# A change to a kernel

A Trainium2 kernel in Tile. Each change is traced through the code before it is run; then its result is given, and at the end why.

## The inputs

From the reference program:

~~~python
D_MODEL = 1024
BATCH = 1
SEQ = 256
DEPTH = 2
N_A_LAYERS = DEPTH // 2
N_B_LAYERS = DEPTH - N_A_LAYERS
N_META = 16
EPS = 1e-6
NEG_INF = -1e30
D_FF = 2816
GLA_HEADS = 4
GLA_DK = D_MODEL // 2 // GLA_HEADS
GLA_DV = D_MODEL // GLA_HEADS
GLA_QK = GLA_HEADS * GLA_DK
GLA_V = GLA_HEADS * GLA_DV
GLA_RANK = 16
GLA_TAU = 16.0
GLA_IN = 2 * GLA_QK + 2 * GLA_V + GLA_RANK
CHUNK = 64
N_Q_HEADS = 16
N_KV_HEADS = 4
HEAD_DIM = 64
GROUP = N_Q_HEADS // N_KV_HEADS
WINDOW = 128
ROT_DIM = HEAD_DIM // 4
ROPE_THETA = 500000.0
DEPTH_2 = 1
HG_HEADS = 4
HG_DK = 128
HG_DV = 128
HG_KEY_WIDTH = HG_HEADS * HG_DK
HG_WIDTH = HG_HEADS * HG_DV
HG_CHUNK = 64
MB_HEADS = 8
MB_DH = 64
MB_WIDTH = MB_HEADS * MB_DH
MB_BLOCK = 256
MB_TOPK = 3
MB_QCHUNK = 16
REL_BUCKETS = 32
REL_MAX_DIST = 128
N_GROUPS = 4
EXPERTS_PER_GROUP = 8
N_EXPERTS = N_GROUPS * EXPERTS_PER_GROUP
TOP_K = 2
EXPERT_HIDDEN = 512
MOE_BLOCK = 128
DN_ALPHA = (2.0 * DEPTH_2) ** 0.25
DN_BETA = (8.0 * DEPTH_2) ** -0.25
def setup_inputs(seed=0):
    out = dict(first_inputs(seed))
    for name, value in second_inputs(seed + 1).items():
        if name != "x":
            out[name + "_2"] = value
    return out
def setup_inputs(seed=0):
    import zlib
    import numpy as np
    out = dict(_drawn_inputs(seed))
    spreads = {}
    factors = {'gla_norm': 2.706,
     'kv_norm': 3.182,
     'swa_sinks': 8.0,
     'b_in_2': 8.0,
     'lb_logits_2': 7.995,
     'hg_norm_g_2': 3.565,
     'rel_bias_2': 3.22,
     'b_group_2': 38.335,
     'b_expert_2': 24.197,
     'ln2_b_2': 2.809}
    for name, (base, spread) in spreads.items():
        noise = np.random.default_rng([zlib.crc32(name.encode()), seed]).standard_normal(out[name].shape)
        drawn = base * np.exp(spread * noise) if base else spread * noise
        out[name] = __import__('jax').numpy.asarray(drawn.astype(out[name].dtype))
    for name, factor in factors.items():
        out[name] = (out[name] * factor).astype(out[name].dtype)
    return out
~~~

## The kernel

This version passes the check below. Parts that the changes do not touch are left out, as marked.

~~~python
import math
from contextlib import ExitStack, contextmanager
import numpy as np
import concourse.bass as bass
import concourse.tile as tile
from concourse import mybir
F32 = mybir.dt.float32
F32R = mybir.dt.float32r
AF = mybir.ActivationFunctionType
ALU = mybir.AluOpType
AX = mybir.AxisListType.X
PSUM = bass.MemoryType.PSUM
P = 128
D = 1024
KT = D // P
NM = 16
S = 256
L = NM + S
DFF = 2816
NF = DFF // P
EPS = 1e-6
CH = 2048
HALF = 1024
NEG = -1e30
NE = 32
CAP = 64
ALPHA = 2.0 ** 0.25
CUTS = ((0, NM), (NM, P), (NM + P, P))
NATIVE_GU = (5,)
NATIVE_DN = ()
RAW2 = 6
XQ = 12
GATHER = {
    (0, 5): (0,), (0, 6): (1,), (1, 5): (2,), (2, 5): (3,),
    (3, 4): (4,), (3, 5): (5,), (3, 6): (6,), (3, 7): (7,),
}
class Weights:
    def __init__(self, raw, n):
        self.raw, self.n, self.parts = raw, n, {}
    def __call__(self, c, n):
        hi, lo = self.parts[c // HALF]
        c %= HALF
        return hi[:, c : c + n], lo[:, c : c + n]
class Net:
    def __init__(self, nc, tc, A, ctx):
        self.nc, self.tc, self.A, self.ctx = nc, tc, A, ctx
        self.V, self.TT = nc.vector, nc.vector.tensor_tensor
        self.stt, self.act = nc.vector.scalar_tensor_tensor, nc.scalar.activation
        self.mmul = nc.tensor.matmul
        self.c = {}
        pool = lambda name, bufs: ctx.enter_context(tc.tile_pool(name=name, bufs=bufs))
        self.const = pool("const", 1)
        self.raw = pool("raw", 5)
        self.whl = pool("whl", 4)
        self.yp = pool("yp", 1)
        self.rings, self.pairs, self.turn, self.half = [self.raw], [self.whl], 0, 0
    @contextmanager
    def dense_pools(self):
        with ExitStack() as st:
            pool = lambda **k: st.enter_context(self.tc.tile_pool(**k))
            self.xp = pool(name="xp", bufs=1)
            self.h = self.xp.tile([P, KT, L], F32, name="h")
            self.tmp = pool(name="tmp", bufs=2)
            self.pmm = pool(name="pmm", bufs=5, space=PSUM)
            self.pax = pool(name="pax", bufs=3, space=PSUM)
            self.xh = self.xp.tile([P, KT, L], F32R, name="xh")
            self.xl = self.xp.tile([P, KT, L], F32R, name="xl")
            yield
    def consts(self, pool, names):
        for k in names:
            ap = self.A[k]
            shape = list(ap.shape)
            if k.startswith("mask_b"):
                n = shape[1] * shape[2]
                raw = self.raw.tile([P, CH], F32, tag="raw", name="raw_mask")[:, :n]
                self.nc.gpsimd.dma_start(raw, ap)
                t = pool.tile(shape, mybir.dt.uint8, name="c_" + k)
                self.V.tensor_copy(t, raw.rearrange("p (l t) -> p l t", t=P))
            else:
                t = pool.tile(shape, F32, name="c_" + k)
                self.nc.gpsimd.dma_start(t, ap)
            self.c[k] = t
    def mm(self, name="mm"):
        return self.pmm.tile([P, 512], F32, tag="mm", name=name)
    def ax(self, name="ax"):
        return self.pax.tile([P, 512], F32, tag="ax", name=name)
    def t(self, n, bufs=7):
        return self.tmp.tile([P, L], F32, tag="t", name="t", bufs=bufs)[:, :n]
    def work(self, n, tag):
        return self.tmp.tile([P, L], F32, tag=tag, name=tag)[:, :n]
    def ln_exp(self, after):
        with self.tc.issue_after(after.ins):
            self.nc.scalar.preload_act_table_set("natural_log_exp_and_others")
    def split(self, hi, lo, src):
        self.nc.scalar.copy(hi, src)
        self.TT(lo, src, hi.bitcast(F32), op=ALU.subtract)
    def load(self, ap, n=CH, start=True):
        ring = self.rings[self.turn % len(self.rings)]
        self.turn += 1
        raw = ring.tile([P, CH], F32, tag="raw", name="raw")
        if start:
            self.nc.sync.dma_start(raw[:, :n], ap)
        return Weights(raw, n)
    def split_weights(self, w, native=()):
        for i, c in enumerate(range(0, w.n, HALF)):
            if i in native:
                continue
            e = min(HALF, w.n - c)
            ring = self.pairs[self.half % len(self.pairs)]
            self.half += 1
            hi = ring.tile([P, HALF], F32R, tag="whi", name="whi")
            lo = ring.tile([P, HALF], F32R, tag="wlo", name="wlo")
            self.split(hi[:, :e], lo[:, :e], w.raw[:, c : c + e])
            w.parts[i] = (hi, lo)
        return w
    def weights(self, ap, n, native=()):
        return self.split_weights(self.load(ap, n), native)
    def mm3(self, ps, w, x, start, stop):
        self.mmul(ps, w[0], x[0], start=start, stop=False)
        self.mmul(ps, w[0], x[1], start=False, stop=False)
        self.mmul(ps, w[1], x[0], start=False, stop=stop)
    def rstd(self, parts, T, n, eps_tile, tag="rstd"):
        ps = self.ax("ps_sum")[:, :T]
# ... lines 124 to 126 left out
        self.act(s, ps, AF.Ln, bias=eps_tile, scale=1.0 / n)
# ... lines 128 to 136 left out
    def square(self, src, T):
        sq = self.t(T)
        self.act(sq, src, AF.Square)
        return sq
    def add_sq(self, acc, src, T, first):
        if first:
            self.act(acc, src, AF.Square)
        else:
            sq = self.square(src, T)
            self.TT(acc, acc, sq, op=ALU.add)
    def linear(self, get, nk, ntile, x, T, evac, lead=False, first=None):
        ps = {}
        def step(w, i, m, k):
            if k == 0:
                ps[m] = self.mm()[:, :T]
            xk = (x[0][:, k, :T], x[1][:, k, :T])
            self.mm3(ps[m], w((k * 2 + i) * P, P), xk, k == 0, k == nk - 1)
            if k == nk - 1:
                if first and m == 0:
                    first()
                evac(m, ps[m])
        c = 0
        if lead:
            ws = [get(0), get(1)]
            for k in range(nk):
                for m in range(4):
                    step(ws[m // 2], m % 2, m, k)
            c = 2
        for c in range(c, ntile // 2):
# ... lines 166 to 184 left out
    def split_x(self, j, k, T):
        src = self.h[:, k, L - T :]
        hi, lo = self.xh[:, k, :T], self.xl[:, k, :T]
        if j is None:
            self.split(hi, lo, src)
            return
        g = self.gains[:, j, k : k + 1]
        self.act(hi, src, AF.Copy, scale=g)
        self.stt(lo, src, g, hi.bitcast(F32), op0=ALU.mult, op1=ALU.subtract)
    def sum_sq(self, T):
        acc = self.work(T, "acc")
        for k in range(KT):
            self.add_sq(acc, self.h[:, k, L - T :], T, k == 0)
        return acc
    def rstd_h(self, T, tag="rstd"):
        return self.rstd([self.sum_sq(T)], T, D, self.eps6, tag)
    def enter(self, j, T):
        for k in range(KT):
            self.split_x(j, k, T)
    def out_proj(self, W, nk, x, T, j, half, nxt, nT, lead=False):
        y = self.y
        acc = self.work(T, "acc")
        last = []
        def evac(m, ps):
            if m < KT - 1:
                self.add_sq(acc, ps, T, m == 0)
            else:
                last.append(self.square(ps, T))
            ins = self.nc.scalar.copy(y[:, m, :T], ps)
            if m == KT - 3:
                self.ln_exp(ins)
# ... lines 216 to 218 left out
        else:
            nh = W.shape[0] // KT
            kk = nk // nh
            for m in range(KT):
# ... lines 223 to 229 left out
                evac(m, ps)
        r = self.rstd([acc] + last, T, D, self.eps6, tag="rstd2")
        gains = self.half_gains if half else self.gains
        for k in range(KT):
# ... lines 234 to 238 left out
    def ffn(self, T, layer, which, nxt, nT, r=None, between=None):
# ... lines 240 to 243 left out
        R = [r]
        def first():
            R[0] = self.rstd_h(T) if r is None else r
        with self.tc.tile_pool(name="ffn", bufs=1) as fp:
            fhi = fp.tile([P, NF, T], F32R, name="fhi")
            flo = fp.tile([P, NF, T], F32R, name="flo")
# ... lines 250 to 263 left out
            def get(c):
                if idx == 0 and c < 2:
                    return self.split_weights(self.early[c])
                return self.weights(A["w_ffn_in"][idx, c], CH)
# ... lines 268 to 273 left out
    def by_token(self, v, vM, vA, c0):
        pv = self.ax("pv")
        for n, (t0, tn) in enumerate(CUTS):
            self.nc.tensor.transpose(
                pv[:tn, n * P : n * P + P], v[:, t0 : t0 + tn], self.c["ident"]
            )
        self.nc.scalar.copy(vM[:, c0 : c0 + P], pv[:NM, :P])
        self.V.tensor_copy(
            vA[:, :, c0 : c0 + P], pv[:, P : 3 * P].rearrange("p (n c) -> p n c", n=2)
        )
    def gla(self):
# ... lines 285 to 287 left out
        R = []
        with self.tc.tile_pool(name="gla", bufs=1) as gp:
            sr = gp.tile([P, 8, T], F32, name="sr")
            for hd in range(4):
                qk = gp.tile([P, 2, T], F32, tag="qk", name="qk", bufs=2)
                vM = gp.tile([NM, 256], F32, tag="vM", name="vM", bufs=2)
                vA = gp.tile([P, 2, 256], F32, tag="vA", name="vA", bufs=2)
                def evac(m, ps):
                    if m < 2:
                        self.TT(qk[:, m], ps, R[0], op=ALU.mult)
                    else:
                        v = self.t(T)
                        self.TT(v, ps, R[0], op=ALU.mult)
                        self.by_token(v, vM, vA, (m - 2) * P)
# ... lines 302 to 307 left out
            def evac_r(m, ps):
                t = self.t(T)
                self.TT(t, ps, R[0], op=ALU.mult)
                self.act(sr[:, m], t, AF.Silu)
# ... lines 312 to 318 left out
    def gla_decay(self, gp, x, r):
        T = L
        wlr = self.raw.tile([P, CH], F32, tag="raw", name="wlr")[:, : KT * NM]
        self.nc.sync.dma_start(wlr, self.A["gla_w_lr"])
        lh = gp.tile([P, KT * NM], F32R, name="lh")
        ll = gp.tile([P, KT * NM], F32R, name="ll")
        self.split(lh, ll, wlr)
        ps = self.mm()[:NM, :T]
# ... lines 327 to 330 left out
        lr = gp.tile([NM + 1, T], F32, name="lr")
# ... lines 332 to 334 left out
        for n, (t0, tn) in enumerate(CUTS):
            z = self.ax("z")[:tn]
            self.mmul(z, lr[:, t0 : t0 + tn], self.c["gla_gate"], start=True, stop=True)
            a = gp.tile([P, 512], F32, tag="gabs", name="gabs", bufs=2)[:tn]
# ... lines 339 to 341 left out
            g = gp.tile([P, 512], F32, name=f"gk{n}")[:tn]
# ... lines 343 to 345 left out
    def gla_head(self, gp, hd, q, k, vM, vA, gk, ot):
        T, TT, stt, mmul, V = L, self.TT, self.stt, self.mmul, self.V
        hs = slice(hd * P, hd * P + P)
        w = lambda n, name: gp.tile([P, n], F32, tag=name, name=name, bufs=2)
# ... lines 350 to 359 left out
        def ex(o, i, c, s):
            bias = (ref if s < 0 else neg)[:, c : c + 1]
            self.act(o, i, AF.Exp, bias=bias, scale=s)
# ... lines 363 to 380 left out
        pm = self.ax("pm")[:NM, :T]
# ... lines 382 to 387 left out
        at, am = w(3 * P, "gat"), w(T, "gam")[:NM]
# ... lines 389 to 411 left out
    def rope(self, dsts, src, T, cos, sin):
        ps = self.ax("ps_rope")[:, :T]
        self.mmul(ps, self.c["rot"], src, start=True, stop=True)
        a = self.t(T)
        self.TT(a, ps, sin, op=ALU.mult)
        b = self.t(T)
        self.TT(b, src, cos, op=ALU.mult)
        for rows, dst in dsts:
            self.TT(dst, a[rows], b[rows], op=ALU.add)
    def shared_kv(self):
        T = L
        self.kz = self.blk.tile([P, 2, 2, L], F32, name="kz")
        self.vA = self.blk.tile([P, 2, 2 * P], F32, name="kvA")
        self.vM = self.blk.tile([NM, 2 * P], F32, name="kvM")
        self.nc.gpsimd.memset(self.kz, 0.0)
        R = []
        def evac(m, ps):
            t = self.t(T)
            self.TT(t, ps, R[0], op=ALU.mult)
            if m < 2:
                halves = [(slice(0, 64), 0), (slice(64, P), 1)]
                dst = [(rows, self.kz[rows, m, z]) for rows, z in halves]
                self.rope(dst, t, T, self.c["cos"], self.c["sin"])
            else:
                self.by_token(t, self.vM, self.vA, (m - 2) * P)
        get = lambda c: self.weights(self.A["w_kv"][c], CH)
        first = lambda: R.append(self.rstd_h(T))
        self.linear(get, KT, 4, (self.xh, self.xl), T, evac, lead=True, first=first)
        return R[0]
    def swa(self):
        nc, A, T = self.nc, self.A, S
        x = (self.xh, self.xl)
        R = []
        with self.tc.tile_pool(name="swa", bufs=1) as sp:
            q = sp.tile([P, 8, T], F32, name="sq")
            oh = sp.tile([P, 8, T], F32R, name="oh")
            ol = sp.tile([P, 8, T], F32R, name="ol")
# ... lines 449 to 451 left out
            def attend(u):
                self.swa_values(sp, po, oh, ol, *u)
            for p2 in range(2):
                def evac(m, ps):
                    t = self.t(T)
                    self.TT(t, ps, R[0], op=ALU.mult)
                    dst = [(slice(0, P), q[:, p2 * 4 + m])]
                    self.rope(dst, t, T, self.c["cos_q"], self.c["sin_q"])
# ... lines 460 to 468 left out
    def swa_scores(self, sp, q, p2, n, jj):
        nk = NM + (n + 1) * P
        mask = self.c["mask_swa%d" % n]
        s = sp.tile([P, 2, 2, L], F32, tag="ss", name="ss", bufs=3)
        st = sp.tile([P, 4, 4], F32, tag="sst", name="sst", bufs=3)
# ... lines 474 to 521 left out
    def swa_values(self, sp, po, oh, ol, p2, n, jj, s):
# ... lines 523 to 525 left out
        for i, (k0, kn) in enumerate(cuts):
# ... lines 527 to 533 left out
            st = sp.tile([P, 512], F32, tag="st", name="st", bufs=3)
# ... lines 535 to 549 left out
    def first_block(self):
        with self.tc.tile_pool(name="blk1", bufs=1) as self.blk:
# ... lines 552 to 563 left out
    def second_block_consts(self):
        self.consts(self.blk, [
            "b_in", "lb", "hg_norm",
        ])
        self.consts(self.attc, ["b_tok", "flip", "mask_b2"])
        self.consts(self.const, ["w_router", "b_router", "descend", "before", "iota"])
        lv = self.raw.tile([P, CH], F32, tag="raw", name="lv")[:, : 9 * P]
        self.nc.gpsimd.dma_start(lv, self.A["levels"])
        self.c["levels"] = self.attc.tile([P, 9 * P], F32R, name="levels")
        self.nc.scalar.copy(self.c["levels"], lv)
        self.wr = self.rel_bias_tiles()
    def rel_bias_tiles(self):
        nc = self.nc
        rb = self.attc.tile([33, 8], F32, name="rb")
        nc.vector.memset(rb, NEG)
        nc.gpsimd.dma_start(rb[:32], self.A["rel_bias"])
        hot = self.raw.tile([P, CH], F32, tag="raw", name="hot")[:33, :384]
        nc.gpsimd.dma_start(hot, self.A["buckets"])
        ps = self.ax("ps_rb")[:8, :384]
        nc.tensor.matmul(ps, rb, hot, start=True, stop=True)
        val = self.raw.tile([P, CH], F32, tag="raw", name="val")[:8, :384]
        nc.vector.tensor_copy(val, ps)
        scr = self.dram.tile([8, 384], F32, name="rb_scr")
        nc.gpsimd.dma_start(scr, val)
        wr = self.attc.tile([P, CH], F32, name="wr")
# ... lines 589 to 591 left out
    def rel_bias_flip(self, wr):
        nc = self.nc
        self.wt = self.attc.tile([P, 8, 256], F32, name="wt")
        wt = self.wt.rearrange("p h c -> p (h c)")
        for i in range(4):
            sl = slice(i * 512, i * 512 + 512)
            pf = self.ax("pf")
            nc.tensor.matmul(pf, self.c["flip"], wr[:, sl], start=True, stop=True)
            nc.vector.tensor_copy(wt[:, sl], pf)
    def lower_bound(self):
        V, TT, C = self.V, self.TT, self.c
        new = lambda n, name: self.blk.tile([P] + n, F32, name=name)
# ... lines 604 to 614 left out
    def mixers(self, right):
        nc, A, T = self.nc, self.A, S
        V, TT, stt, act, mmul = self.V, self.TT, self.stt, self.act, self.mmul
        C = self.c
        x = (self.xh, self.xl)
        bias = C["b_in"]
        nbias = self.blk.tile([P, 4], F32, name="nbias")
        V.tensor_scalar(nbias, bias[:, 4:8], -1.0, None, op0=ALU.mult)
        lb, oml = self.lower_bound()
        with self.tc.tile_pool(name="mix", bufs=1) as mp:
            def t_(n, name, dt=F32, tag=None):
                return mp.tile([P] + n, dt, tag=tag or name, name=name)
# ... lines 627 to 632 left out
            def silu(dst, src, b):
                s = self.t(T)
                act(s, src, AF.Sigmoid, bias=b)
                stt(dst, src, b, s, op0=ALU.add, op1=ALU.mult)
# ... lines 637 to 662 left out
            def lin(m0, m1, lead=False):
                get = lambda c: self.weights(A["w_in_2"][m0 // 2 + c], CH)
                ev = lambda m, ps: evac(m0 + m, ps)
                self.linear(get, KT, m1 - m0, x, T, ev, lead)
            def tok(dst, j):
                bb = C["b_tok"][:, j * 512 : j * 512 + 512]
                ev = lambda n, ps: TT(dst[:, n], ps, bb, op=ALU.add)
                self.linear_tok(A["w_tok_2"][j], x, ev)
            lin(4, 8, lead=True)
            lin(0, 4)
            ap = right.enter_context(self.tc.tile_pool(name="att", bufs=1, side="right"))
            at = ap.tile([P, 4, 3, P], F32, name="hat")
# ... lines 675 to 690 left out
            raw2 = self.tc.tile_pool(name="raw2", bufs=RAW2, side="right")
# ... lines 692 to 721 left out
            def product(w, n, kk):
                ts = slice(n * P, n * P + P)
                for j in range(2):
                    wh, wl = w(kk % 2 * D + j * 512, 512)
                    mmul(z[n][j], ch[:, kk, ts], wh, start=kk == 0, stop=False)
                    mmul(z[n][j], cl[:, kk, ts], wh, start=False, stop=False)
                    mmul(z[n][j], ch[:, kk, ts], wl, start=False, stop=kk == KT - 1)
# ... lines 729 to 742 left out
    def hgrn_scores(self, mp, at, hp, q, k, lfh, lfl):
        T = S
        V, TT, mmul, C = self.V, self.TT, self.mmul, self.c
        LV = C["levels"]
        hs = slice(2 * hp, 2 * hp + 2)
        for lv in range(9):
            if lv % 2 == 0 and lv < 8:
                exps = mp.tile([P, 2, 2, T], F32, tag="hex", name="hex", bufs=3)
# ... lines 751 to 796 left out
    def hgrn_out(self, at, vi, sg, o, oh, ol):
        T = S
# ... lines 799 to 814 left out
    def moba(self, mp, q, k, v, oh, ol):
        T = S
        V, mmul = self.V, self.mmul
        cols = (slice(0, P), slice(P, 3 * P))
        def scores(hd):
            hp, rows = hd // 2, slice(hd % 2 * 64, hd % 2 * 64 + 64)
            ps = self.ax("pms")
            both = mp.tile([P, 2, 512], F32, tag="hex", name="ms", bufs=3)
            s = both[:, 0, : 3 * P]
            st = mp.tile([P, 4], F32, tag="mst", name="mst", bufs=3)
# ... lines 825 to 843 left out
            for n, cs in enumerate(cols):
                V.tensor_scalar(s[:, cs], s[:, cs], st[:, 2 + n : 3 + n], None, op0=ALU.mult)
            return s, both[:, 1, : 3 * P]
        po = {}
        def values(hd, s, pT):
            hp, rows = hd // 2, slice(hd % 2 * 64, hd % 2 * 64 + 64)
            if hd % 2 == 0:
                po[0] = self.mm("pmo")[:, :T]
            pt = self.ax("pmt")[:, : 3 * P]
            for i in range(3):
                sl = slice(i * P, i * P + P)
                self.nc.tensor.transpose(pt[:, sl], s[:, sl], self.c["ident"])
            self.nc.scalar.copy(pT, pt)
            vs = slice(hd * 64, hd * 64 + 64)
            mmul(po[0][rows], v[:, 0, vs], pT[:, : 2 * P], start=True, stop=False)
            mmul(po[0][rows, P:], v[:, 1, vs], pT[:, 2 * P :], start=False, stop=True)
            if hd % 2:
                self.split(oh[:, hp], ol[:, hp], po[0])
        s = scores(0)
        for hd in range(8):
            nxt = scores(hd + 1) if hd < 7 else None
            values(hd, *s)
            s = nxt
    def layer_stats(self, pool, src):
        bs = pool.tile([P, 2, 6], F32, tag="bs", name="bs", bufs=2)
        for j in range(2):
            self.V.bn_stats(bs[:, j], src[j])
        mv = pool.tile([P, 2], F32, tag="mv", name="mv", bufs=2)
        self.V.bn_aggr(mv, bs)
        sd = pool.tile([P, 1], F32, tag="sd", name="sd", bufs=2)
        self.act(sd, mv[:, 1:2], AF.Sqrt, bias=self.eps5)
        self.V.reciprocal(sd, sd)
        return mv[:, 0:1], sd
    def normalise(self, dst, src, mean, r, g, b):
        self.stt(dst, src, mean, g, op0=ALU.subtract, op1=ALU.mult)
        self.stt(dst, dst, r, b, op0=ALU.mult, op1=ALU.add)
    def layer_norm_route(self, z, ln1):
        xt = self.yp.tile([P, 2, D], F32, tag="y", name="xt")
        xf = self.h
        with self.tc.tile_pool(name="rt", bufs=1, side="right") as rt:
# ... lines 884 to 904 left out
    def route(self, rt, pl):
# ... lines 906 to 908 left out
        C = self.c
        t_ = lambda n, name: rt.tile([P, 2] + n, F32, name=name)
# ... lines 911 to 915 left out
        def first_max(src, n, name):
            m = t_([1], name + "m")
            V.reduce_max(m, src, axis=AX)
            oh = t_([n], name + "o")
            TT(oh, src, bc(m, n), op=ALU.is_ge)
            i = t_([1], name + "i")
            order = C["descend"][:, :n].rearrange("p (o n) -> p o n", o=1)
            TT(oh, oh, order.broadcast_to([P, 2, n]), op=ALU.mult)
            V.reduce_max(i, oh, axis=AX)
            TT(oh, oh, bc(i, n), op=ALU.is_ge)
            return m, oh
# ... lines 927 to 939 left out
        small = lambda name, shape, dt=F32: self.const.tile([P] + shape, dt, name=name)
        rank, wgt = small("rank", [2, 32]), small("wgt", [2, 32])
        mmul = nc.tensor.matmul
# ... lines 943 to 955 left out
        )
        ts_(rank, rank, -1.0, None, op0=ALU.add)
        cm = rt.tile([P, 1], F32, name="cm")
        V.reduce_max(cm, pr[:, 64:96], axis=AX)
# ... lines 960 to 978 left out
    def pm(self, name):
        return self.pm_pool.tile([P, 512], F32, tag="pm", name=name)
    def moe(self, xt, rank, wgt, ci, out):
        nc, tc = self.nc, self.tc
        with ExitStack() as st:
            pool = lambda **k: st.enter_context(tc.tile_pool(reuse_waits="tile", **k))
            mo = pool(name="moe", bufs=1)
            self.rings, self.turn = [self.raw2] * RAW2 + [self.raw] * 5, 0
            self.pairs, self.half = [self.whl] * 4, 0
            pacc = pool(name="pacc", bufs=1, space=PSUM)
            self.pgu = pool(name="pgu", bufs=2, space=PSUM)
            self.pm_pool = pool(name="pm", bufs=2, space=PSUM)
            xth = mo.tile([P, 2, D], F32R, name="xth")
            xtl = mo.tile([P, 2, D], F32R, name="xtl")
            ln2 = mo.tile([P, 2, D], F32, name="ln2")
            nc.gpsimd.dma_start(ln2, self.A["ln2"])
            acc = [
                [pacc.tile([P, 512], F32, name=f"acc{n}{j}") for j in range(2)]
                for n in range(2)
            ]
            ml = dict(name="ml", bufs=1, reuse_waits="tile")
            ET = mybir.EngineType
            engines = {ET.PE, ET.Activation, ET.DVE}
            with tc.tile_pool(**ml) as ml, tc.manual_schedule(engines=engines):
                self.experts(ml, xt, xth, xtl, rank, wgt, acc)
            rv = nc.values_load(ci[0:1, 0:1])
            with tc.If(rv > CAP):
                self.overflow(xth, xtl, rank, wgt, acc)
            self.layer_norm_out(ln2, acc, out)
    def experts(self, ml, xt, xth, xtl, rank, wgt, acc):
        nc, A, C = self.nc, self.A, self.c
        V, TT, stt, mmul, act = self.V, self.TT, self.stt, self.mmul, self.act
        tile_ = lambda shape, tag, bufs=1, dt=F32: ml.tile(
# ... lines 1012 to 1015 left out
        sch, scl = (ml.tile([P, P], F32R, name=name) for name in ("sch", "scl"))
        self.split(sch, scl, self.scaled)
        fold = ml.tile([P, CAP], F32, name="fold")
        TT(fold, C["ident"][:, :CAP], C["ident"][:, CAP:], op=ALU.add)
        pieces = []
        for e in range(NE + 1):
            if e < NE:
                pieces += [("gu", e, k) for k in range(KT)]
            if e:
# ... lines 1025 to 1027 left out
        def loads():
            ring = len(self.rings)
            while len(chunks) < nchunk and (
                len(chunks) < ring or left[len(chunks) - ring] == 0
            ):
                kind, e, k = pieces[2 * len(chunks)]
                src = A["w_gu"] if kind == "gu" else A["w_dn"]
                chunks.append(self.load(src[e, k // 2]))
        def native(i):
            kind, _, k = pieces[i]
            return k in (NATIVE_GU if kind == "gu" else NATIVE_DN)
        def splits():
            while done["split"] < len(pieces) and done["live"] < len(self.pairs):
                i = done["split"]
                done["split"] += 1
                if native(i):
                    continue
                ring = self.pairs[self.half % len(self.pairs)]
                self.half += 1
                hi = ring.tile([P, HALF], F32R, tag="whi", name="whi")
                lo = ring.tile([P, HALF], F32R, tag="wlo", name="wlo")
                w = chunks[i // 2]
                self.split(hi, lo, w.raw[:, i % 2 * D : i % 2 * D + D])
                w.parts[i % 2] = (hi, lo)
                done["live"] += 1
                left[i // 2] -= 1
                loads()
        def product(i, pss, xs, first, last):
            w = chunks[i // 2]
            for j in range(2):
                sl = slice(j * 512, j * 512 + 512)
                if native(i):
                    wj = w.raw[:, i % 2 * D + j * 512 : i % 2 * D + j * 512 + 512]
                    mmul(pss[j], xs.bitcast(F32), wj, start=first, stop=last)
                else:
                    hi, lo = w.parts[i % 2]
                    mmul(pss[j], xs, hi[:, sl], start=first, stop=False)
                    mmul(pss[j], xs, lo[:, sl], start=False, stop=last)
            if native(i):
                left[i // 2] -= 1
            else:
                done["live"] -= 1
            loads()
            splits()
        G, xq = {}, {}
        def one_hot(q):
            es = slice(4 * q, 4 * q + 4)
            G[q] = tile_([P, 2, 4, 2, CAP], "G", 2, F32R)
            io = C["iota"].rearrange("p (o c) -> p o c", o=1).broadcast_to([P, 4, CAP])
            for z in range(2):
                for n in range(2):
                    col = rank[:, n, es].rearrange("p (e o) -> p e o", o=1)
                    col = col.broadcast_to([P, 4, CAP])
                    TT(G[q][:, n, :, z], io, col, op=ALU.is_equal)
        def gather(q, k):
            ps = self.pm("pg")
            for z, src in enumerate((xth, xtl)):
                for n in range(2):
                    pz = ps[:, z * 256 : z * 256 + 256]
                    xk = src[:, n, k * P : k * P + P]
                    mmul(pz, xk, G[q][:, n, :, 0], start=n == 0, stop=n == 1)
            return ps
        def gathered(q, k, ps, copy):
            xq[q, k] = tile_([P, 4, 2, CAP], "xq", XQ, F32R)
            copy(xq[q, k], ps.rearrange("p (z e c) -> p e z c", z=2, e=4))
        def gate_up(i, e, k, pss):
            xs = xq[e // 4, k][:, e % 4].rearrange("p z c -> p (z c)")
            product(i, pss, xs, k == 0, k == KT - 1)
        def copy_sums(pss):
            gs = tile_([P, 2, 512], "gs")
            for j in range(2):
                nc.scalar.copy(gs[:, j], pss[j])
            return gs
        def turn(gs):
            ps = self.pm("pht")
            for j in range(2):
                for k in range(4):
                    po = ps[:, (4 * j + k) * CAP : (4 * j + k + 1) * CAP]
                    mmul(po, gs[:, j, k * P : k * P + P], fold, start=True, stop=True)
            return ps
        def hidden(ps):
            sl = tile_([P, 4 * CAP], "sl")
            act(sl, ps[:, : 4 * CAP], AF.Silu)
            hid = tile_([P, 4 * CAP], "hid")
            TT(hid, sl, ps[:, 4 * CAP :], op=ALU.mult)
            return hid
        def hidden_split(hid):
            hT = tile_([P, 4, 2, CAP], "hT", 1, F32R)
            hv = hid.rearrange("p (k c) -> p k c", k=4)
            self.split(hT[:, :, 0], hT[:, :, 1], hv)
            return hT
        def slots(e):
            ps = self.pm("psT")
            ge = [
                G[e // 4][:, n, e % 4].rearrange("p z c -> p (z c)").bitcast(F32)
                for n in range(2)
            ]
            for n in range(2):
                nc.tensor.transpose(ps[:, n * P : n * P + P], ge[n], C["ident"])
            pw = ps[:, 2 * P : 2 * P + 1]
            for n in range(2):
                mmul(pw, ge[n], wgt[:, n, e : e + 1], start=n == 0, stop=n == 1)
            return ps
        def slots_copy(ps):
            sT = tile_([P, 2 * P], "sT", 1, F32R)
            nc.scalar.copy(sT, ps[:, : 2 * P])
            ws = tile_([P, 1], "ws")
            V.tensor_copy(ws, ps[:, 2 * P : 2 * P + 1])
            return sT, ws
        def down(i, k, py, hT):
            product(i, py, hT[:, k].rearrange("p z c -> p (z c)"), k == 0, k == 3)
        def weighted(py, ws):
            y = self.yp.tile([P, 2, 2, 512], F32R, tag="y", name="ye")
            for j in range(2):
                act(y[:, 0, j], py[j], AF.Copy, scale=ws)
                yh = y[:, 0, j].bitcast(F32)
                stt(y[:, 1, j], py[j], ws, yh, op0=ALU.mult, op1=ALU.subtract)
            return y
        def scatter(e, sT, y):
            for n in range(2):
                for j in range(2):
                    for z in range(2):
                        mmul(
                            acc[n][j],
                            sT[:, n * P : n * P + P],
                            y[:, z, j],
                            start=False,
                            stop=e == NE - 1 and z == 1,
                        )
        loads()
        splits()
        one_hot(0)
        for n in range(2):
            for j in range(2):
                cs = slice(j * 512, j * 512 + 512)
                for i, (s, x) in enumerate(((sch, xth), (sch, xtl), (scl, xth))):
                    mmul(acc[n][j], s, x[:, n, cs], start=i == 0, stop=False)
        pend = {}
        for k in range(2):
            pend[k] = gather(0, k)
        gs = sT = ws = y = None
        i = 0
        for e in range(-1, NE):
            nxt = e + 1
            q, x = divmod(nxt, 4)
            if nxt < NE:
                pss = [self.pgu.tile([P, 512], F32, tag="gu", name="gu") for _ in range(2)]
            for k in range(KT):
                if e < 0:
                    gathered(0, k, pend.pop(k), V.tensor_copy if k % 2 else nc.scalar.copy)
                if nxt < NE:
                    gate_up(i, nxt, k, pss)
                    i += 1
                if e < 0 and k + 2 < KT:
                    pend[k + 2] = gather(0, k + 2)
                for gq, gk, ps in pend.pop("gather", ()):
                    gathered(gq, gk, ps, nc.scalar.copy)
                if k == 3 and x == 0 and q + 1 < NE // 4:
                    one_hot(q + 1)
                if e >= 0:
                    if k == 1:
                        ph = turn(gs)
                    elif k == 2:
                        hid = hidden(ph)
                        if e:
                            scatter(e - 1, sT, y)
                    elif k == 3:
                        hT = hidden_split(hid)
                        pT = slots(e)
                    elif k == 4:
                        sT, ws = slots_copy(pT)
                if q + 1 < NE // 4:
                    for gk in GATHER.get((x, k), ()):
                        pend.setdefault("gather", []).append((q + 1, gk, gather(q + 1, gk)))
            for gq, gk, ps in pend.pop("gather", ()):
                gathered(gq, gk, ps, nc.scalar.copy)
            if nxt < NE:
                gs = copy_sums(pss)
            if e >= 0:
                py = [self.pm("py") for _ in range(2)]
                for k in range(4):
                    down(i, k, py, hT)
                    i += 1
                y = weighted(py, ws)
        scatter(NE - 1, sT, y)
    def layer_norm_out(self, ln2, acc, out):
        with self.tc.tile_pool(name="ln", bufs=1) as ln:
            for n in range(2):
                mean, r = self.layer_stats(ln, acc[n])
                v = ln.tile([P, D], F32, tag="v", name="v", bufs=2)
                for j in range(2):
                    cs = slice(j * 512, j * 512 + 512)
                    self.normalise(v[:, cs], acc[n][j], mean, r, ln2[:, 0, cs], ln2[:, 1, cs])
                    self.nc.sync.dma_start(out[n * P : n * P + P, cs], v[:, cs])
    def overflow(self, xth, xtl, rank, wgt, acc):
        nc, A, C = self.nc, self.A, self.c
        V, TT = nc.vector, nc.vector.tensor_tensor
        mmul = nc.tensor.matmul
        with ExitStack() as st:
            pool = lambda **k: st.enter_context(self.tc.tile_pool(**k))
            ov = pool(name="ov", bufs=1)
            dr = pool(name="ovd", bufs=1, space=bass.MemoryType.DRAM)
            over = ov.tile([P, 2, NE], F32, name="over")
            V.tensor_scalar(over, rank, CAP - 0.5, None, op0=ALU.is_ge)
            TT(over, over, wgt, op=ALU.mult)
            wT = ov.tile([NE, S], F32, name="wT")
            ps = self.pm("pw")
            for n in range(2):
                nc.tensor.transpose(ps[:NE, n * P : n * P + P], over[:, n], C["ident"])
            V.tensor_copy(wT, ps[:NE, :S])
            scr = dr.tile([NE, S], F32, name="w_scr")
            nc.sync.dma_start(scr, wT)
            x1 = ov.tile([P, KT, S], F32, name="x1")
            for k in range(KT):
                ps = self.pm("ox")[:, :S]
                for n in range(2):
                    for z, src in enumerate((xth, xtl)):
# ... lines 1245 to 1248 left out
            ya = ov.tile([P, KT, S], F32, name="ya")
            V.memset(ya, 0.0)
            with self.tc.For_i(0, NE, 1) as e:
                wb = ov.tile([P, S], F32, name="wb")
                row = scr[bass.ds(e, 1), :]
                nc.sync.dma_start(wb, row.broadcast_to([P, S]))
                hid = ov.tile([P, 4, S], F32, name="ohid")
                hacc = ov.tile([P, 8, S], F32, name="hacc")
                V.memset(hacc, 0.0)
                for c in range(4):
                    w = self.raw.tile([P, CH], F32, tag="raw", name="ow")
                    nc.sync.dma_start(w, A["w_gu"][bass.ds(e, 1), c].rearrange("o p n -> (o p) n"))
                    for m in range(8):
                        ps = self.pm("og")[:, :S]
                        for kk in range(2):
                            mmul(
# ... lines 1265 to 1275 left out
                for c in range(2):
                    w = self.raw.tile([P, CH], F32, tag="raw", name="ow")
                    nc.sync.dma_start(w, A["w_dn"][bass.ds(e, 1), c].rearrange("o p n -> (o p) n"))
                    for m in range(8):
                        ps = self.pm("od")[:, :S]
                        for kk in range(2):
                            mmul(
# ... lines 1283 to 1289 left out
            for n in range(2):
                for j in range(2):
                    ps = self.pm("ot")
                    for k in range(4):
                        src = ya[:, j * 4 + k, n * P : n * P + P]
                        nc.tensor.transpose(ps[:, k * P : k * P + P], src, C["ident"])
                    t = ov.tile([P, 512], F32, name="ot")
                    V.tensor_copy(t, ps)
                    TT(acc[n][j], acc[n][j], t, op=ALU.add)
    def setup(self):
        nc = self.nc
        new = lambda shape, name: self.const.tile(shape, F32, name=name)
        self.consts(self.const, ["gains", "ident"])
        w_in = self.A["w_ffn_in"]
        self.early = [self.load(w_in[0, c], start=False) for c in range(2)]
        def start(k, n, half=None):
            nc.sync.dma_start(self.h[:, k : k + n], self.A["h0"][:, k : k + n])
            for c in range(0 if half is None else 2):
                sl = slice(half * HALF, half * HALF + HALF)
                nc.sync.dma_start(self.early[c].raw[:, sl], w_in[0, c, :, sl])
# ... lines 1310 to 1312 left out
        self.gains = self.c["gains"]
        self.half_gains = new([P, 13, KT], "half_gains")
        nc.scalar.mul(self.half_gains, self.gains, 0.5)
        self.ones = new([P, P], "ones")
        nc.vector.memset(self.ones, 1.0)
        self.eps6 = new([P, 1], "eps6")
        nc.vector.memset(self.eps6, EPS)
        self.eps5 = new([P, 1], "eps5")
        nc.vector.memset(self.eps5, 1e-5)
        self.mhalf_eps = {id(self.eps6): -0.5 * EPS, id(self.eps5): -0.5e-5}
        self.y = self.yp.tile([P, KT, L], F32, tag="y", name="y")
        self.scaled = new([P, P], "scaled")
        nc.vector.tensor_scalar(self.scaled, self.c["ident"], ALPHA, None, op0=ALU.mult)
def kmajor(w, cols):
    K, M = w.shape
    return np.ascontiguousarray(
        w.reshape(K // P, P, M // cols, cols).transpose(2, 1, 0, 3)
    ).reshape(M // cols, P, K // P * cols)
def layouts(i):
# ... lines 1332 to 1334 left out
    o["h0"] = np.ascontiguousarray(h0.T.reshape(KT, P, L).transpose(1, 0, 2))
    gains = np.concatenate([a["norm_gains"].reshape(12, D), a["kv_norm"][None]])
    o["gains"] = np.ascontiguousarray(gains.reshape(13, KT, P).transpose(2, 0, 1))
    w = a["w_ffn_in"].reshape(4, D, 2, NF, P).transpose(0, 1, 3, 2, 4)
# ... lines 1339 to 1390 left out
    for name, src, n in (("w_gu", "w_gate_up_2", 4), ("w_dn", "w_down_2", 2)):
        w = a[src][0].reshape(NE, n, 2, P, D).transpose(0, 1, 3, 2, 4)
        o[name] = np.ascontiguousarray(w).reshape(NE, n, P, CH)
    ln = np.concatenate([a["ln2_g_2"], a["ln2_b_2"]])
    o["ln2"] = np.ascontiguousarray(np.broadcast_to(ln, (P, 2, D)))
    f = np.float32
    inv = np.power(f(500000.0), -np.arange(0, 16, 2, dtype=f) / f(16))
    ang = np.arange(L, dtype=f)[None] * inv[:, None]
    cos, sin = np.ones((2, 64, L), f), np.zeros((2, 64, L), f)
    cos[:, :8] = cos[:, 8:16] = np.cos(ang)
# ... lines 1401 to 1409 left out
    o["rot"] = rot
    i0, j0 = np.arange(P)[:, None], np.arange(P)[None]
    neg = lambda ok: np.where(ok, f(0), f(-1e30))
    m0 = np.zeros((P, NM), f)
# ... lines 1414 to 1418 left out
    o["tri_m"] = np.concatenate([le[:16, :16], np.ones((16, S))], axis=1).astype(np.float32) / 16
    o["mask_b1"] = le[:, None].copy()
    o["flip"] = np.ascontiguousarray(np.eye(P, dtype=f)[::-1])
    dist = 255 - np.arange(384)
    d = np.maximum(dist, 1).astype(f)
    big = 16 + (np.log(d / f(16)) / f(math.log(8.0)) * f(16)).astype(np.int32)
    bucket = np.where(dist < 0, 32, np.where(dist < 16, dist, np.minimum(big, 31)))
    o["buckets"] = (np.arange(33)[:, None] == bucket[None]).astype(f)
    si, ti = np.arange(P)[:, None], np.arange(P)[None]
    levels = [si > ti, si <= ti]
    masks = []
# ... lines 1430 to 1443 left out
def build(nc, A, out):
    with tile.TileContext(nc) as tc, ExitStack() as ctx:
        net = Net(nc, tc, A, ctx)
        with net.dense_pools():
            net.setup()
            net.first_block()
            dram = tc.tile_pool(name="dram", bufs=1, space=bass.MemoryType.DRAM)
            right = ExitStack()
            with tc.tile_pool(name="blk2", bufs=1) as net.blk, dram as net.dram:
                attc = tc.tile_pool(name="attc", bufs=1, side="right")
                net.attc = right.enter_context(attc)
                net.ffn(S, 1, 1, None, S, between=net.second_block_consts)
                routed = net.mixers(right)
        net.moe(*routed, out)
def kernel(**inputs):
# ... lines 1459 to 1462 left out
    for name, a in layouts(inputs).items():
        arrays["in_" + name] = a
        A[name] = nc.dram_tensor(
            "in_" + name, a.shape, mybir.dt.from_np(a.dtype), kind="ExternalInput"
        ).ap()
    out = nc.dram_tensor("out_0_dram", (S, D), F32, kind="ExternalOutput").ap()
# ... lines 1469 to 1472 left out
~~~

## The check

Each version is built for the chip and then run in the instruction-level simulator with its race detector on. The run must end, and the outputs must be finite and agree with the reference within bounds. A version can fail by a data race, a semaphore race, a deadlock, NaN or inf, wrong values, a read of memory that it has not written, or a refusal by the build. The simulator fills memory that was never written with NaN and refuses most reads of bytes that still belong to an earlier tile. Tile gives a tile its slot at its first write; tiles of one tag take their slots in the order in which the code first writes them, while other ready work may be reordered; a deadlock over slots is found when the kernel is built.

## Change 1, to the kernel above

~~~diff
--- before.py
+++ after.py
@@ -26,9 +26,11 @@
 CAP = 64
 ALPHA = 2.0 ** 0.25
 CUTS = ((0, NM), (NM, P), (NM + P, P))
-NATIVE_GU = (5,)
+NATIVE_GU = (1,)
 NATIVE_DN = ()
 RAW2 = 6
+WHL2 = 1
+SCATTER = {2: (0, 0), 4: (0, 1), 8: (1, 0), 9: (1, 1)}
 XQ = 12
 GATHER = {
     (0, 5): (0,), (0, 6): (1,), (1, 5): (2,), (2, 5): (3,),
@@ -1068,7 +1070,6 @@
             else:
                 done["live"] -= 1
             loads()
-            splits()
         G, xq = {}, {}
         def one_hot(q):
             es = slice(4 * q, 4 * q + 4)
@@ -1098,13 +1099,10 @@
             for j in range(2):
                 nc.scalar.copy(gs[:, j], pss[j])
             return gs
-        def turn(gs):
-            ps = self.pm("pht")
-            for j in range(2):
-                for k in range(4):
-                    po = ps[:, (4 * j + k) * CAP : (4 * j + k + 1) * CAP]
-                    mmul(po, gs[:, j, k * P : k * P + P], fold, start=True, stop=True)
-            return ps
+        def turn(ps, gs, j):
+            for k in range(4):
+                po = ps[:, (4 * j + k) * CAP : (4 * j + k + 1) * CAP]
+                mmul(po, gs[:, j, k * P : k * P + P], fold, start=True, stop=True)
         def hidden(ps):
             sl = tile_([P, 4 * CAP], "sl")
             act(sl, ps[:, : 4 * CAP], AF.Silu)
@@ -1143,17 +1141,11 @@
                 yh = y[:, 0, j].bitcast(F32)
                 stt(y[:, 1, j], py[j], ws, yh, op0=ALU.mult, op1=ALU.subtract)
             return y
-        def scatter(e, sT, y):
-            for n in range(2):
-                for j in range(2):
-                    for z in range(2):
-                        mmul(
-                            acc[n][j],
-                            sT[:, n * P : n * P + P],
-                            y[:, z, j],
-                            start=False,
-                            stop=e == NE - 1 and z == 1,
-                        )
+        def scatter(e, sT, y, n, j):
+            st = sT[:, n * P : n * P + P]
+            last = e == NE - 1
+            mmul(acc[n][j], st, y[:, 0, j], start=False, stop=False)
+            mmul(acc[n][j], st, y[:, 1, j], start=False, stop=last)
         loads()
         splits()
         one_hot(0)
@@ -1165,7 +1157,7 @@
         pend = {}
         for k in range(2):
             pend[k] = gather(0, k)
-        gs = sT = ws = y = None
+        gs = prev = new = None
         i = 0
         for e in range(-1, NE):
             nxt = e + 1
@@ -1185,31 +1177,44 @@
                 if k == 3 and x == 0 and q + 1 < NE // 4:
                     one_hot(q + 1)
                 if e >= 0:
-                    if k == 1:
-                        ph = turn(gs)
+                    if k == 0:
+                        ph = self.pm("pht")
+                        turn(ph, gs, 0)
+                    elif k == 1:
+                        turn(ph, gs, 1)
                     elif k == 2:
                         hid = hidden(ph)
-                        if e:
-                            scatter(e - 1, sT, y)
                     elif k == 3:
                         hT = hidden_split(hid)
                         pT = slots(e)
                     elif k == 4:
-                        sT, ws = slots_copy(pT)
+                        new = slots_copy(pT)
+                if e > 0 and k in SCATTER:
+                    scatter(e - 1, *prev, *SCATTER[k])
                 if q + 1 < NE // 4:
                     for gk in GATHER.get((x, k), ()):
                         pend.setdefault("gather", []).append((q + 1, gk, gather(q + 1, gk)))
+                if k < KT - 1:
+                    splits()
             for gq, gk, ps in pend.pop("gather", ()):
                 gathered(gq, gk, ps, nc.scalar.copy)
             if nxt < NE:
                 gs = copy_sums(pss)
+            splits()
             if e >= 0:
                 py = [self.pm("py") for _ in range(2)]
                 for k in range(4):
                     down(i, k, py, hT)
                     i += 1
-                y = weighted(py, ws)
-        scatter(NE - 1, sT, y)
+                    if e > 0 and KT + k in SCATTER:
+                        scatter(e - 1, *prev, *SCATTER[KT + k])
+                    if k < 3:
+                        splits()
+                prev = (new[0], weighted(py, new[1]))
+                splits()
+        for n in range(2):
+            for j in range(2):
+                scatter(NE - 1, *prev, n, j)
     def layer_norm_out(self, ln2, acc, out):
         with self.tc.tile_pool(name="ln", bufs=1) as ln:
             for n in range(2):
~~~

### Trace

1. The diff, hunk by hunk.
 - Constants: `NATIVE_GU` goes from `(5,)` to `(1,)`. `WHL2` is new and nothing printed reads it. `SCATTER` maps steps 2, 4, 8, 9 to `acc[n][j]`.
 - `product`: the closing `splits()` goes (tags `whi`/`wlo`, counter `done["live"]`).
 - `turn`: takes `ps`, `gs`, `j` and does one half, 4 matmuls (tag `pm`).
 - `scatter`: does one `(n, j)`, two matmuls into one `acc` bank.
 - `gs = prev = new = None` replaces `sT`, `ws`, `y`.
 - Main loop: `turn` at k = 0 and 1; `new = slots_copy(pT)` at k = 4; scatters by `SCATTER`; `splits()` after each step; `prev` set at the end of the iteration; four scatters after the loop (tags `sT`, `ws`, `y`, `pm`).

2. Native piece k = 1. It lies in the second half of its chunk, `i % 2 * D` = 1024, so j = 0, 1 read columns 1024..1535 and 1536..2047 of `w.raw`, inside CH = 2048. The operands are `xs.bitcast(F32)` and an F32 raw tile, a matching pair. k = 0 still carries `start` and k = 7 `stop`. The chunk's `left` is decremented by the split of k = 0 and by the native product of k = 1. The initial `left` values are in left-out lines; one of the two halves is native here, exactly as with k = 5. This closes.

3. Can a product now run without its split pair? The first `splits()` takes pieces 0, 2, 3, 4 and `live` = 4. Each gate_up with k < 7 is followed by `if k < KT - 1: splits()`, k = 7 by the call after `copy_sums`, down 0..2 by `if k < 3`, and down 3 by the call after `weighted`. Hence every non-native product before e = 31 lowers `live` to 3 and a split restores 4 before the next product. A native product frees nothing, and the loop condition `done["live"] < len(self.pairs)` stops the call. The slot taken is that of the product just emitted, so its readers are already written. At e = 31 no gate_up runs and the four remaining pairs are dn 31's. No `KeyError` and no slot cycle here.

4. `pm` tag, 2 slots. In e = -1, k = 5, gathers for 6 and 7 are outstanding when `gather(1, 0)` comes third. Its slot holds gather 6, whose copy is an ACT instruction at k = 6. In front of that copy ACT has the split emitted at the end of k = 5, which needs only product 5, earlier on PE. No cycle. For e ≥ 0, `ph` is first written at k = 0 after both readers of the old `py[0]` in `weighted`, stays until `hidden` at k = 2, and no `GATHER` key has k < 4. Each fold matmul is a single one with `start=True` and disjoint columns, so the clearing of written-bits that the Trainium skill's PSUM page describes loses no partial sum.

5. `gs` has one slot. It is written by `copy_sums` at the end of iteration e and read by both halves at k = 0 and 1 of iteration e + 1, before the next `copy_sums`. Closed.

6. `y` and `ws`. The old `y` is read by scatters at 2, 4, 8, 9, all emitted before `weighted` writes the next `ye` after down 3. `ws` is read by `weighted` of the same iteration, before the next k = 4. Both close.

7. `sT`. Is the old one finished when the next is written? The writer is `sT = tile_([P, 2 * P], "sT", 1, F32R)` followed by `nc.scalar.copy(sT, ps[:, : 2 * P])`: one slot. The declaration `tile_ = lambda shape, tag, bufs=1, dt=F32` makes the third argument the buffer count.
 - Iteration e = 0: k = 4 writes sT(0); no scatter, since `e > 0` fails; at the end `prev = (sT(0), y(0))`.
 - Iteration e = 1: k = 2 issues `scatter(0, *prev, 0, 0)`, reading sT(0).
 - k = 4: `new = slots_copy(pT)` is emitted first and makes sT(1), whose first write needs the single slot. Only afterwards come `scatter(0, *prev, 0, 1)` at the same k, and the scatters for (1, 0) after down 0 (8) and (1, 1) after down 1 (9). All three read sT(0).
 So sT(1) cannot get its slot until PE has finished step 9 of e = 1. In the earlier version all scatters of e - 1 stood at k = 2, ahead of this write.

8. Can PE reach step 9 while ACT stands at that copy? `tc.manual_schedule(engines=engines)` names PE, Activation and DVE, so the written order is kept on each. After the split at the end of k = 3 the live pairs of e = 1 are gate_up 4, 5, 6, 7 of expert 2. PE can do those. The pairs for dn 1, pieces 0 and 1, come from `splits()` at the ends of k = 4 and 5, whose `hi` copies are ACT instructions behind the blocked `slots_copy`. Down 0 therefore waits on ACT, and the scatters at 8 and 9 stand on PE behind down 0.
 A second edge confirms it: `psT` still holds one of the two `pm` slots, read only by `slots_copy`, while `py` needs both. The cycle is ACT copy into sT(1) → release of sT(0) → PE scatter (1, 0) → PE down 0 → ACT split → ACT copy into sT(1).

9. Could another schedule escape? Moving the split ahead of `slots_copy` on ACT is not open under the manual order, and `py` would still wait for `psT`. The cycle closes at e = 1 whatever the timings are.

10. Remaining places. The final loop scatters expert 31 with `stop` on its last matmul per bank, four banks, and the intermediate ones use `start=False` onto the groups opened before the loop. Expert e is scattered in iteration e + 1 into each `(n, j)` once. The sums would be right if the order could run.

11. Weighing: one fault, certain on every schedule: a one-slot `sT` whose old tile is still read after the new tile's first write, with PE and ACT each waiting on the other. The forecast is a deadlock over slots, expected to be found when the kernel is built, before any value is computed.

Verdict before the run: it deadlocks (chance of passing: 3 in 100).

### Result

The version deadlocked.

~~~text
DeadlockException: Deadlock detected!
Tile sT_15436 (needed by I-15437, InstTensorCopy from kernel.py::1131) is waiting for a slot of tag 'sT' (without tag= or offset=, a tile's tag is its name) of pool 'ml' (bufs=1); all of that tag's slots are held by sT_15288.
Tile raw_15459 (needed by I-15460, InstDMACopy from kernel.py::104) is waiting for a slot of tag 'raw' (without tag= or offset=, a tile's tag is its name) of pool 'raw2' (bufs=6); all of that tag's slots are held by raw_15158, raw_15244, raw_15246, raw_15392, raw_15394, raw_15430.
Tile raw_15546 (needed by I-15547, InstDMACopy from kernel.py::104) is waiting for a slot of tag 'raw' (without tag= or offset=, a tile's tag is its name) of pool 'raw' (bufs=5); all of that tag's slots are held by raw_15248, raw_15282, raw_15309, raw_15332, raw_15390.
If the tiles on a line above must be live at the same time, raise bufs= for their tag or give some of them another tag.
  line 1474, in kernel: build(nc, A, out)
  line 1450, in build: with tile.TileContext(nc) as tc, ExitStack() as ctx:
~~~

## Trying a fix

Steps 7 and 8 found it. `sT_15436`, wanted by I-15437 at line 1131, is the new tile of `slots_copy`; `sT_15288` in pool 'ml' (bufs=1) is the one `prev` still carries to the later scatters. The `raw` lines list loads waiting behind that cycle. A repair must let both `sT` tiles live.

~~~diff
--- before.py
+++ after.py
@@ -1128,5 +1128,5 @@
             return ps
         def slots_copy(ps):
-            sT = tile_([P, 2 * P], "sT", 1, F32R)
+            sT = tile_([P, 2 * P], "sT", 2, F32R)
             nc.scalar.copy(sT, ps[:, : 2 * P])
             ws = tile_([P, 1], "ws")
~~~

Expert e's `sT` is written while that of e - 1 is live; the one of e - 2 had its last scatter at step 9 of iteration e - 1, so two slots suffice. `ws` and `y` need no second slot. The new cost is 256 elements of four bytes, 1 KiB per partition in `ml`, whose total rests partly on left-out lines. Running out of SBUF is the main risk, then a slot cycle that this one hid; neither looks likely. Chance of passing: 85 in 100.

The patched version passed the check.

The run confirms that two `sT` slots remove the cycle and that 1 KiB more per partition fits; the patched version was not run on a chip. The patch cures the fault without added order and keeps the whole change, giving up only that space. "A repair must let both `sT` tiles live" is too strong: four scatters ahead of `slots_copy` would also do, but would give up part of the spread.

## Why change 1 failed

A tile's slot is free for the next tile of its tag only after the old tile's last read. With one slot, every read of the old tile therefore has to be able to finish without anything that stands behind the new tile's first write. That a slot is given at the first write comes from the check's description; the message shows the old `sT` still holding the only slot.

In the original kernel all scatters of e - 1 stood at k = 2, before `slots_copy` at k = 4, so one slot sufficed.

On a chip. The build stops while the instructions are being ordered, so no program exists and nothing reaches a chip.

The trace in hindsight. The forecast was right. Step 7 decided it: it set the one slot against the place of `slots_copy` and counted three later readers. Step 8 closed the cycle through down 0, `psT` and the splits; its pairs 4, 5, 6, 7 recount correctly. Steps 8 and 9 rest on `tc.manual_schedule(engines=engines)` keeping the written order, an inference from the name that no printed line defines; the outcome agrees with it. Step 2 leans on `left`, whose initial values are left out. Step 4 is wrong for e = 0, where no old `py[0]` exists and `ph` follows the gathers of e = -1, which are copied before it; nothing turns on that. The patched version differs from the failing one only in the `sT` count, so its pass bears out that the matters of steps 2 to 6 and 10 do not fail the check. The trace named no second fault, and none showed.

To carry over. When reads of a tile are spread to later steps of a pipelined loop, compare the last read of the old tile with the first write of the next one under the same tag, and, where a read of the old tile cannot finish without something that stands behind that write, require as many slots as tiles live together.
